# A change to a kernel

A Trainium2 kernel in Tile for eight cores. Each change is traced through the code before it is run; then its result is given, and at the end why.

## The inputs

From the reference program:

~~~python
D_MODEL = 1024
BATCH = 1
SEQ = 512
DEPTH = 1
N_ATTN_HEADS = 8
HEAD_DIM = 64
ATTN_WIDTH = N_ATTN_HEADS * HEAD_DIM
MOBA_BLOCK = 256
MOBA_TOPK = 3
MOBA_Q_BLOCK = 64
N_SGU_GROUPS = 8
SGU_GROUP_DIM = 64
SGU_WIDTH = N_SGU_GROUPS * SGU_GROUP_DIM
SGU_CHUNK = 128
D_FF = 2816
CONV_WIDTH = 3
N_MOD = 6
EPS = 1e-6
IN_WIDTH = 3 * ATTN_WIDTH + 2 * SGU_WIDTH + 2 * D_MODEL
kernel_name = 'hybrid_moba_gmlp_convffn_adaln'
_drawn_inputs = setup_float32
def setup_float32(seed: int = 0) -> dict:
    key = jax.random.key(0)
    ks = jax.random.split(key, 18)
    def nrm(k, shape, scale):
        return jax.random.normal(k, shape, jnp.float32) * scale
    L = DEPTH
    return {
        'x': nrm(ks[0], (BATCH, SEQ, D_MODEL), 1.0),
        'c': nrm(ks[1], (BATCH, D_MODEL), 1.0),
        'w_mod': nrm(ks[2], (L, D_MODEL, N_MOD * D_MODEL), 0.5 * D_MODEL ** -0.5),
        'b_mod': nrm(ks[3], (L, N_MOD * D_MODEL), 0.02),
        'g_mix': 1.0 + nrm(ks[4], (L, D_MODEL), 0.05),
        'w_in': nrm(ks[5], (L, D_MODEL, IN_WIDTH), D_MODEL ** -0.5),
        'g_sgu': 1.0 + nrm(ks[6], (L, SGU_WIDTH), 0.05),
        'w_sgu_s': nrm(ks[7], (L, N_SGU_GROUPS, SGU_CHUNK, SGU_CHUNK), SGU_CHUNK ** -0.5),
        'b_sgu_s': 1.0 + nrm(ks[8], (L, N_SGU_GROUPS, SGU_CHUNK), 0.1),
        'w_attn_br': nrm(ks[9], (L, ATTN_WIDTH, D_MODEL), ATTN_WIDTH ** -0.5),
        'w_sgu_br': nrm(ks[10], (L, SGU_WIDTH, D_MODEL), SGU_WIDTH ** -0.5),
        'w_out': nrm(ks[11], (L, D_MODEL, D_MODEL), D_MODEL ** -0.5),
        'g_ffn': 1.0 + nrm(ks[12], (L, D_MODEL), 0.05),
        'w_up': nrm(ks[13], (L, D_MODEL, 2 * D_FF), D_MODEL ** -0.5),
        'w_conv': nrm(ks[14], (L, CONV_WIDTH, 2 * D_FF), CONV_WIDTH ** -0.5),
        'b_conv': nrm(ks[15], (L, 2 * D_FF), 0.02),
        'w_down': nrm(ks[16], (L, D_FF, D_MODEL), D_FF ** -0.5),
        'g_final': 1.0 + nrm(ks[17], (D_MODEL,), 0.05),
    }
def setup_float32(seed=0):
    import zlib
    import numpy as np
    out = dict(_drawn_inputs(seed))
    spreads = {}
    factors = {'b_mod': 2.904,
     'g_mix': 6.102,
     'g_sgu': 8.0,
     'b_sgu_s': 5.113,
     'g_ffn': 4.069,
     'b_conv': 8.0}
    for name, (base, spread) in spreads.items():
        noise = np.random.default_rng([zlib.crc32(name.encode()), seed]).standard_normal(out[name].shape)
        drawn = base * np.exp(spread * noise) if base else spread * noise
        out[name] = jnp.asarray(drawn.astype(out[name].dtype))
    for name, factor in factors.items():
        out[name] = (out[name] * factor).astype(out[name].dtype)
    return out
def setup_inputs():
    return {k: jnp.asarray(v).astype(jnp.bfloat16) for k, v in setup_float32(0).items()}
~~~

## The kernel

This version passes the check below.

~~~python
import concourse.bass as bass
from concourse.libnrt import PhysicalAddress, get_dma_mask_from_physical, logical_to_physical_core_id
from concourse import mybir
BF = mybir.dt.bfloat16
F32 = mybir.dt.float32
ACT = mybir.ActivationFunctionType
ALU = mybir.AluOpType
AX = mybir.AxisListType
SEQ8 = ("core_a", "core_b", "hbm")
EPS = 1e-6
NEG = -1e30
SYNC = mybir.DependencyInfo(mybir.DependencyClass.Sync, mybir.DependencyReason.DATA)
BLK = [(0, 128), (128, 128), (256, 96)]
def input_shard_spec():
    return {
        "x": (None, SEQ8, None),
        "c": (None, SEQ8),
        "w_mod": (None, SEQ8, None),
        "w_down": (None, SEQ8, None),
        "w_attn_br": (None, None, SEQ8),
        "w_sgu_br": (None, None, SEQ8),
        "w_out": (None, SEQ8, None),
        "g_sgu": (None, SEQ8),
        "w_sgu_s": (None, SEQ8, None, None),
        "b_sgu_s": (None, SEQ8, None),
    }
def kernel(tc, ins, outs):
    nc = tc.nc
    V, S, G, T, P = nc.vector, nc.scalar, nc.gpsimd, nc.tensor, nc.sync
    x, c, w_mod, b_mod, g_mix = ins["x"], ins["c"], ins["w_mod"], ins["b_mod"], ins["g_mix"]
    w_in, g_sgu, w_sgu, b_sgu = ins["w_in"], ins["g_sgu"], ins["w_sgu_s"], ins["b_sgu_s"]
    w_ab, w_sb, w_out, g_ffn = ins["w_attn_br"], ins["w_sgu_br"], ins["w_out"], ins["g_ffn"]
    w_up, w_conv, b_conv, w_down, g_fin = ins["w_up"], ins["w_conv"], ins["b_conv"], ins["w_down"], ins["g_final"]
    out = outs[0]
    from contextlib import ExitStack
    es = ExitStack()
    cp = es.enter_context(tc.sbuf_pool(name="cp", bufs=1))
    psp = es.enter_context(tc.psum_pool(name="psp", bufs=1))
    def sb(shape, dt, name):
        return cp.tile(shape, dt, name=name)
    bank = [0]
    order8 = (5, 6, 2, 4, 3, 0, 1, 7)
    def ps(dt=F32, b=None):
        if b is None:
            b = order8[bank[0] % 8]; bank[0] += 1
        return psp.tile([128, 512 if dt == F32 else 1024], dt, name=f"ps{b}", tag=f"b{b}")
    E = mybir.EngineType
    es.enter_context(tc.manual_schedule(engines={E.PE, E.Activation, E.DVE, E.SP, E.Pool}))
    def gate(load, inst):
        tc.add_manual_dep(load.ins, inst.ins.name, SYNC, reason="keep the DMA queues free for the exchange")
        return load
    c_sb = sb([128, 1], BF, "c_sb")
    x_sb = sb([64, 1024], BF, "x_sb")
    wmod = sb([128, 6144], BF, "wmod")
    vec_sb = sb([48, 128], BF, "vec_sb")
    gmx_sb = sb([8, 128], BF, "gmx_sb")
    gff_sb = sb([8, 128], BF, "gff_sb")
    win = sb([128, 8, 576], BF, "win")
    P.dma_start(out=x_sb[:], in_=x[0, :, :])
    S.dma_start(out=c_sb[:], in_=c[0, :].rearrange("(p o) -> p o", o=1))
    S.preload_act_table(ACT.Abs_reciprocal_sqrt)
    P.dma_start(out=wmod[:, 0:2048], in_=w_mod[0, :, 0:2048])
    S.dma_start(out=vec_sb[:], in_=b_mod[0, :].rearrange("(j p) -> j p", p=128))
    pid = nc.sync.partition_id()
    def load_win(dst, col, n):
        return P.dma_start(out=win[:, :, dst:dst + n],
                           in_=w_in[0, :, bass.ds(pid * n + col, n)].rearrange("(c p) n -> p c n", p=128))
    load_win(0, 0, 64)
    load_win(64, 512, 64)
    P.dma_start(out=gmx_sb[:], in_=g_mix[0, :].rearrange("(j p) -> j p", p=128))
    idf = sb([128, 128], F32, "idf")
    idb = sb([128, 128], BF, "idb")
    ones = sb([128, 128], BF, "ones")
    zer = sb([128, 512], BF, "zer")
    mskN = sb([128, 128], BF, "mskN")
    mskT = sb([128, 128], BF, "mskT")
    tri = sb([128, 128], BF, "tri")
    mhalf = sb([128, 4], F32, "mhalf")
    epsT = sb([128, 1], F32, "epsT")
    qT = sb([128, 512], BF, "qT"); kT = sb([128, 512], BF, "kT")
    vaug = sb([128, 4, 65], BF, "vaug")
    m16 = sb([128, 16], F32, "m16")
    esel = sb([128, 2, 32], BF, "esel")
    pair = sb([128, 128], F32, "pair")
    G.memset(idf[:], 0.0)
    G.affine_select(out=idf[:], in_=idf[:], compare_op=ALU.not_equal, fill=1.0, base=0, pattern=[[-1, 128]], channel_multiplier=1)
    V.memset(zer[:], 0.0)
    V.memset(ones[:], 1.0)
    V.memset(mhalf[:], -0.5)
    V.memset(epsT[:], EPS)
    G.memset(mskN[:], 0.0)
    G.affine_select(out=mskN[:], in_=mskN[:], compare_op=ALU.is_ge, fill=NEG, base=0, pattern=[[-1, 128]], channel_multiplier=1)
    G.memset(mskT[:], 0.0)
    G.affine_select(out=mskT[:], in_=mskT[:], compare_op=ALU.is_ge, fill=NEG, base=0, pattern=[[1, 128]], channel_multiplier=-1)
    G.memset(tri[:], 1.0)
    G.affine_select(out=tri[:], in_=tri[:], compare_op=ALU.is_ge, fill=0.0, base=0, pattern=[[1, 128]], channel_multiplier=-1)
    def warm(n):
        pwm = ps()
        for _ in range(n):
            T.matmul(pwm[:], lhsT=zer[:, 0:128], rhs=zer[:], start=True, stop=True, skip_group_check=True)
    modA_s = sb([128, 16], F32, "modA_s"); modA_d = sb([128, 8, 16], F32, "modA_d")
    modM_s = sb([128, 24], F32, "modM_s"); modM_d = sb([128, 8, 24], F32, "modM_d")
    modG_s = sb([1, 1024], BF, "modG_s"); modG_d = sb([8, 1024], BF, "modG_d")
    xn_s = [sb([128, 256], BF, f"xn_s{i}") for i in range(2)]
    xn_d = [sb([128, 8, 256], BF, f"xn_d{i}") for i in range(2)]
    ss_s = sb([128, 4], F32, "ss_s"); ss_d = sb([128, 8, 4], F32, "ss_d")
    gt_s = sb([128, 2, 512], BF, "gt_s")
    at_s = [sb([128, 256], BF, f"at_s{i}") for i in range(2)]
    at_d = [sb([128, 8, 256], BF, f"at_d{i}") for i in range(2)]
    z_s = [sb([128, 1024], BF, f"z_s{i}") for i in range(4)]
    z_d = [sb([128, 1024], BF, f"z_d{i}") for i in range(4)]
    h2_s = [sb([128, 256], BF, f"h2_s{i}") for i in range(2)]
    h2_d = [sb([128, 8, 256], BF, f"h2_d{i}") for i in range(2)]
    y_s = [sb([128, 1024], BF, f"y_s{i}") for i in range(4)]
    y_d = [sb([128, 1024], BF, f"y_d{i}") for i in range(4)]
    o_s = [sb([128, 256], BF, f"o_s{i}") for i in range(2)]
    o_d = [sb([128, 8, 256], BF, f"o_d{i}") for i in range(2)]
    for t in o_d:
        V.memset(t[:], 0.0)
    cc = es.enter_context(tc.collective(
        replica_groups=[list(range(8))], sems=23,
        shared_outs=[t[:] for t in (modA_d, modM_d, modG_d, *xn_d, ss_d, *at_d, *z_d, *h2_d, *y_d, *o_d)]))
    nsem = [0]
    def gather(d, s, pat="R p f -> S p R f"):
        sem = cc.sems[nsem[0]]; nsem[0] += 1
        inc = cc.remote_dma_broadcast_einops(d, s, remote_sem=sem, repeat=pat)
        cc.wait_inc(sem, inc, acquire=[d])
    def a2a(d, s, pat="R p (S s) -> S p R s"):
        sem = cc.sems[nsem[0]]; nsem[0] += 1
        inc = cc.remote_dma_broadcast_einops(d, s, remote_sem=sem, rearrange=pat)
        cc.wait_inc(sem, inc, acquire=[d])
    sqx = sb([64, 1024], BF, "sqx"); ssx = sb([64, 2], F32, "ssx"); rsx = sb([64, 1], F32, "rsx")
    tnh = sb([128, 1], F32, "tnh"); chalf = sb([128, 1], F32, "chalf"); cact = sb([128, 1], BF, "cact")
    warm(9)
    V.tensor_scalar(chalf[:], c_sb[:], 0.5, None, ALU.mult)
    V.scalar_tensor_tensor(sqx[:, 512:1024], x_sb[:, 512:1024], 1.0 / 1024, x_sb[:, 512:1024], ALU.mult, ALU.mult, accum_out=ssx[:, 1:2])
    S.activation(sqx[:, 0:512], x_sb[:, 0:512], ACT.Square, scale=1.0 / 32, accum_out=ssx[:, 0:1])
    ssq = sb([64, 1], F32, "ssq")
    V.tensor_tensor(ssq[:], ssx[:, 0:1], ssx[:, 1:2], ALU.add)
    V.tensor_copy(idb[:], idf[:])
    S.activation(rsx[:], ssq[:], ACT.Abs_reciprocal_sqrt, bias=epsT[0:64])
    S.preload_act_table(ACT.Gelu_apprx_tanh)
    S.activation(tnh[:], c_sb[:], ACT.Tanh, scale=0.5)
    xn = sb([64, 1024], BF, "xn")
    def mod_mm(j0, n, pm=None):
        pm = pm or ps()
        for j in range(n):
            T.matmul(pm[:, j:j + 1], lhsT=wmod[:, (j0 + j) * 128:(j0 + j + 1) * 128], rhs=cact[:],
                     start=(j == 0), stop=True, skip_group_check=True)
        return pm
    vec = sb([128, 56], F32, "vec")
    b8 = sb([128, 48], F32, "b8")
    vt = ps(BF)
    T.transpose(vt[:, 0:48], vec_sb[:], idb[0:48, 0:48])
    pt = [ps(BF) for _ in range(2)]
    for h in range(2):
        V.tensor_scalar(xn[:, 512 * h:512 * h + 512], x_sb[:, 512 * h:512 * h + 512], rsx[:], None, ALU.mult)
        for k in range(4):
            kk = 4 * h + k
            T.transpose(pt[h][:, k * 64:k * 64 + 64], xn[:, kk * 128:kk * 128 + 128], idb[0:64, 0:64])
    warm(2)
    V.tensor_copy(xn_s[0][:], pt[0][:, 0:256])
    last_xn = V.tensor_copy(xn_s[1][:], pt[1][:, 0:256])
    V.scalar_tensor_tensor(cact[:], tnh[:], 1.0, chalf[:], ALU.add, ALU.mult)
    V.tensor_copy(vec[:, 0:48], vt[:, 0:48])
    V.tensor_scalar(b8[:], vec[:, 0:48], 0.125, None, ALU.mult)
    pmA = mod_mm(0, 16)
    last_modA = V.tensor_tensor(modA_s[:], pmA[:, 0:16], b8[:, 0:16], ALU.add)
    gather(xn_d[0][:], xn_s[0][:])
    gather(modA_d[:], modA_s[:])
    gather(xn_d[1][:], xn_s[1][:])
    mA = sb([128, 16], F32, "mA")
    mMF = sb([128, 24], F32, "mMF")
    mM = mMF[:, 0:8]; mF = mMF[:, 8:24]
    wbr = sb([128, 8, 128], BF, "wbr")
    wo = sb([128, 1024], BF, "wo")
    cv = sb([8, 352], BF, "cv")
    gate(load_win(128, 2048, 64), last_modA)
    load_win(192, 1536, 64)
    load_win(256, 1024, 64)
    load_win(320, 2560, 128)
    load_win(448, 3584, 128)
    wsg = sb([128, 128], BF, "wsg")
    bsg = sb([128, 1], BF, "bsg")
    gsg = sb([128, 64], BF, "gsg")
    P.dma_start(out=wsg[:], in_=w_sgu[0, 0, :, :])
    P.dma_start(out=bsg[:], in_=b_sgu[0, 0, :].rearrange("(p o) -> p o", o=1))
    P.dma_start(out=gsg[:], in_=g_sgu[0:1, :].broadcast_to([128, 64]))
    P.dma_start(out=gff_sb[:], in_=g_ffn[0, :].rearrange("(j p) -> j p", p=128))
    load_mod = lambda j0, n: P.dma_start(out=wmod[:, 128 * j0:128 * (j0 + n)], in_=w_mod[0, :, 128 * j0:128 * (j0 + n)])
    def load_wbr(i, w):
        return P.dma_start(out=wbr[64 * i:64 * i + 64], in_=w[0, :, :].rearrange("(r p) n -> p r n", p=64))
    load_wbr(0, w_ab)
    load_mod = lambda j0, n: P.dma_start(out=wmod[:, 128 * j0:128 * (j0 + n)], in_=w_mod[0, :, 128 * j0:128 * (j0 + n)])
    bgf = sb([1, 1024], BF, "bgf")
    eighth = sb([1, 1], BF, "eighth")
    pt2 = ps(BF)
    for k in range(8):
        T.transpose(pt2[:, k * 64:k * 64 + 64], x_sb[:, k * 128:k * 128 + 128], idb[0:64, 0:64])
    pg1 = ps(BF)
    T.transpose(pg1[:, 0:8], gmx_sb[:], idb[0:8, 0:8])
    V.tensor_copy(vec[:, 48:56], pg1[:, 0:8])
    xT = sb([128, 8, 64], F32, "xT")
    S.activation(xT[:].rearrange("p a b -> p (a b)"), pt2[:, 0:512], ACT.Copy)
    V.memset(qT[64:128, :], 0.0)
    V.memset(kT[64:128, :], 0.0)
    V.memset(vaug[:], 1.0)
    V.tensor_reduce(mA[:], modA_d[:].rearrange("p r f -> p f r"), AX.X, ALU.add)
    A1 = sb([128, 8], F32, "A1")
    V.scalar_tensor_tensor(A1[:], mA[:, 8:16], 1.0, vec[:, 48:56], ALU.add, ALU.mult)
    hT = sb([128, 8, 512], BF, "hT")
    for k in range(8):
        xnv = xn_d[k // 4][:].rearrange("p r (c s) -> p c r s", c=4)[:, k % 4]
        hk = hT[:, k].rearrange("p (r s) -> p r s", r=8)
        if k in (2, 5):
            S.activation(hk, xnv, ACT.Identity, scale=A1[:, k:k + 1], bias=mA[:, k:k + 1])
        else:
            V.tensor_scalar(hk, xnv, A1[:, k:k + 1], mA[:, k:k + 1], ALU.mult, ALU.add)
    warm(7)
    pq = ps(b=0); pk = ps(b=1)
    for i, k in enumerate((0, 1, 2, 3, 4, 6, 5, 7)):
        T.matmul(pq[0:64, :], lhsT=win[:, k, 0:64], rhs=hT[:, k], start=(i == 0), stop=(i == 7))
        T.matmul(pk[64:128, :], lhsT=win[:, k, 64:128], rhs=hT[:, k], start=(i == 0), stop=(i == 7))
    S.activation(qT[0:64, :], pq[0:64, :], ACT.Copy, scale=0.125)
    V.tensor_copy(kT[0:64, :], pk[64:128, :])
    def nat(p, t, w, c0, n, st):
        for k in range(8):
            T.matmul(p[:, w:w + n], lhsT=hT[:, k, t * 128:t * 128 + 128], rhs=win[:, k, c0:c0 + n],
                     start=(k == 0 and st), stop=(k == 7), skip_group_check=True)
    gvu = sb([128, 4, 128], F32, "gvu")
    sqv = sb([128, 4, 64], F32, "sqv")
    negm = sb([128, 4], F32, "negm")
    dg = sb([128, 512], BF, "dg")
    wsgT = sb([128, 128], BF, "wsgT")
    gff = sb([128, 8], F32, "gff")
    cvT = sb([128, 3, 8], F32, "cvT")
    PT = [sb([128, 384], BF, "PT0"), sb([128, 4, 256], BF, "PT1")]
    ssr = sb([128, 4], F32, "ssr"); rsv = sb([128, 4], F32, "rsv")
    vsn = sb([128, 4, 64], BF, "vsn")
    comb = sb([128, 4, 128], BF, "comb")
    rec = sb([128, 4, 1], F32, "rec")
    def score(i, b):
        p = ps(b=b)
        n = (i + 1) * 128
        T.matmul(p[:, 0:n], lhsT=qT[:, i * 128:n], rhs=kT[:, 0:n], start=True, stop=False, skip_group_check=True)
        T.matmul(p[:, i * 128:n], lhsT=idb[:], rhs=mskN[:], start=False, stop=True, skip_group_check=True)
        return p
    def row_max(i, p):
        V.tensor_reduce(negm[:, i:i + 1], p[:, 0:(i + 1) * 128], AX.X, ALU.max, negate=True)
    def diag(i):
        V.tensor_scalar(dg[:, i * 128:i * 128 + 128], idb[:], negm[:, i:i + 1], None, ALU.mult)
    def square(t):
        return V.scalar_tensor_tensor(sqv[:, t], gvu[:, t, 0:64], 1.0, gvu[:, t, 0:64], ALU.mult, ALU.mult, accum_out=ss_s[:, t:t + 1])
    def score_T(p, o, kt, c0, first):
        c0 = max(c0, kt * 128)
        n = (256 if c0 < 256 else 512) - c0
        T.matmul(p[:, o:o + n], lhsT=kT[:, kt * 128:kt * 128 + 128], rhs=qT[:, c0:c0 + n], start=first, stop=False, skip_group_check=True)
        T.matmul(p[:, o:o + n], lhsT=ones[:], rhs=dg[:, c0:c0 + n], start=False, stop=kt * 128 < c0, skip_group_check=True)
        if c0 == kt * 128:
            T.matmul(p[:, o:o + 128], lhsT=idb[:], rhs=mskT[:], start=False, stop=True, skip_group_check=True)
    pv = [ps(b=2), ps(b=5)]
    pS = {}
    for u in range(2):
        for t in range(2):
            nat(pv[u], 2 * u + t, t * 128, 128, 128, t == 0)
        for i, b in (((1, 3), (0, 4)), ((3, 6), (2, 7)))[u]:
            pS[i] = score(i, b)
    for u in range(2):
        S.activation(gvu[:, 2 * u:2 * u + 2], pv[u][:, 0:256].rearrange("p (t n) -> p t n", t=2), ACT.Gelu_apprx_tanh)
    S.preload_act_table(ACT.Exp)
    row_max(1, pS[1]); row_max(0, pS[0])
    diag(1); diag(0)
    for t in range(4):
        last_ss = square(t)
    gather(ss_d[:], ss_s[:])
    gate(load_wbr(1, w_sb), last_ss)
    load_mod(16, 24)
    row_max(3, pS[3]); row_max(2, pS[2])
    diag(3); diag(2)
    pT0 = ps(b=3)
    score_T(pT0, 0, 0, 0, True)
    score_T(pT0, 256, 1, 0, False)
    S.activation(PT[0][:], pT0[:, 0:384], ACT.Exp)
    pvv = ps(b=0)
    for t in range(4):
        nat(pvv, t, t * 64, 256, 64, t == 0)
    V.tensor_reduce(ssr[:], ss_d[:].rearrange("p r f -> p f r"), AX.X, ALU.add)
    V.tensor_scalar(ssr[:], ssr[:], 1.0 / 512, EPS, ALU.mult, ALU.add)
    G.tensor_tensor(rsv[:], ssr[:], mhalf[:], ALU.pow)
    V.tensor_copy(vaug[:, :, 0:64], pvv[:, 0:256].rearrange("p (t n) -> p t n", t=4))
    pg = [ps(b=2), ps(b=4)]
    def gate_mm(g, ks):
        for k in ks:
            T.matmul(pg[g][:], lhsT=win[:, k, 320 + 128 * g:448 + 128 * g], rhs=hT[:, k], start=(k == 0), stop=(k == 7))
    gate_mm(0, range(0, 2))
    pT1 = [ps(b=5), ps(b=6)]
    for kt in range(4):
        score_T(pT1[kt // 2], 256 * (kt % 2), kt, 256, kt % 2 == 0)
    S.activation(PT[1][:, 0:2].rearrange("p a b -> p (a b)"), pT1[0][:], ACT.Exp)
    S.activation(PT[1][:, 2:4].rearrange("p a b -> p (a b)")[:, 0:384], pT1[1][:, 0:384], ACT.Exp)
    pw = ps(BF, b=1)
    T.transpose(pw[:, 0:128], wsg[:], idb[:])
    T.transpose(pw[:, 128:136], gff_sb[:], idb[0:8, 0:8])
    V.tensor_tensor(wsgT[:], pw[:, 0:128], tri[:], ALU.mult)
    V.tensor_copy(gff[:], pw[:, 128:136])
    def keysT(i, kt):
        if i < 2:
            o = 256 * kt + 128 * (i - kt)
            return PT[0][:, o:o + 128]
        o = 128 * (i - max(kt, 2))
        return PT[1][:, kt, o:o + 128]
    po = [ps(b=7), ps(b=1)]
    pmx = [ps(b=3), ps(b=5)]
    psg = [ps(BF, b=0), ps(BF, b=6)]
    pov = [p[:, 0:130].rearrange("p (t n) -> p t n", t=2) for p in po]
    ts = [slice(0, 2), slice(2, 4)]
    def values(u):
        for j in range(2):
            i = 2 * u + j
            for kt in range(i + 1):
                T.matmul(po[u][:, j * 65:j * 65 + 65], lhsT=keysT(i, kt), rhs=vaug[:, kt],
                         start=(j == 0 and kt == 0), stop=(kt == i), skip_group_check=True)
    def head(u):
        V.reciprocal(rec[:, ts[u]], pov[u][:, :, 64:65])
        V.tensor_tensor(comb[:, ts[u], 0:64], pov[u][:, :, 0:64], rec[:, ts[u]].broadcast_to([128, 2, 64]), ALU.mult)
    def sgu_norm(u):
        for t in range(2 * u, 2 * u + 2):
            V.scalar_tensor_tensor(vsn[:, t], gvu[:, t, 0:64], rsv[:, t:t + 1], gsg[:], ALU.mult, ALU.mult)
    def sgu_mix(u):
        T.matmul(pmx[u][:, 0:128], lhsT=wsgT[:], rhs=vsn[:, ts[u]].rearrange("p t n -> p (t n)"), start=True, stop=True)
    def sgu_out(u):
        V.scalar_tensor_tensor(comb[:, ts[u], 64:128], pmx[u][:, 0:128].rearrange("p (t n) -> p t n", t=2), bsg[:], gvu[:, ts[u], 64:128], ALU.add, ALU.mult)
    def flip(u):
        for j in range(2):
            T.transpose(psg[u][:, j * 128:j * 128 + 128], comb[:, 2 * u + j], idb[:])
    values(0); head(0)
    gate_mm(0, range(2, 5))
    sgu_norm(0); sgu_mix(0); sgu_norm(1); sgu_out(0)
    values(1); head(1)
    gate_mm(0, range(5, 6))
    flip(0)
    S.activation(at_s[0][:], psg[0][:, 0:256], ACT.Copy, scale=0.5)
    gather(at_d[0][:], at_s[0][:])
    gate_mm(0, range(6, 7))
    sgu_mix(1); sgu_out(1)
    gate_mm(0, range(7, 8))
    flip(1)
    last_at = S.activation(at_s[1][:], psg[1][:, 0:256], ACT.Copy, scale=0.5)
    gather(at_d[1][:], at_s[1][:])
    S.activation(gt_s[:, 0], pg[0][:], ACT.Tanh, scale=0.5)
    gate_mm(1, range(0, 3))
    gate_mm(1, range(3, 8))
    S.activation(gt_s[:, 1], pg[1][:], ACT.Tanh, scale=0.5)
    S.preload_act_table(ACT.Abs_reciprocal_sqrt)
    pmM = mod_mm(16, 24, ps(b=5))
    V.tensor_tensor(modM_s[:], pmM[:, 0:24], b8[:, 16:40], ALU.add)
    gather(modM_d[:], modM_s[:])
    V.memset(esel[:], 0.0)
    V.memset(eighth[:], 0.125)
    V.tensor_reduce(m16[:], idb[:].rearrange("p (r i) -> p i r", i=16), AX.X, ALU.add)
    V.tensor_reduce(pair[:, 0:32], idf[:].rearrange("p (r i) -> p i r", i=32), AX.X, ALU.add)
    for u in range(2):
        V.tensor_copy(esel[:, u, 16 * u:16 * u + 16], m16[:])
    for u in range(1, 4):
        V.tensor_copy(pair[:, 32 * u:32 * u + 32], pair[:, 0:32])
    wup = sb([128, 8, 704], BF, "wup")
    wdn = sb([128, 3, 1024], BF, "wdn")
    gfb = sb([128, 256], BF, "gfb")
    def load_wup(kh, h):
        return P.dma_start(out=wup[:, 4 * kh:4 * kh + 4, 352 * h:352 * h + 352],
                           in_=w_up[0, 512 * kh:512 * kh + 512, bass.ds(pid * 352 + 2816 * h, 352)].rearrange("(c p) n -> p c n", p=128))
    gate(P.dma_start(out=wo[:], in_=w_out[0, :, :]), last_at)
    load_mod(40, 8)
    P.dma_start(out=bgf[:], in_=b_mod[0:1, 5120:6144])
    for h in range(2):
        P.dma_start(out=cv[4 * h:4 * h + 3, :], in_=w_conv[0, :, bass.ds(pid * 352 + 2816 * h, 352)])
        P.dma_start(out=cv[4 * h + 3:4 * h + 4, :], in_=b_conv[0:1, bass.ds(pid * 352 + 2816 * h, 352)])
    load_wup(0, 0)
    load_wup(0, 1)
    load_wup(1, 0)
    mT = sb([128, 512], BF, "mT")
    A2 = sb([128, 8], F32, "A2")
    m1 = [sb([128, 256], BF, f"m1{u}") for u in range(2)]
    m2 = [sb([128, 256], BF, f"m2{u}") for u in range(2)]
    for u in range(2):
        pa = ps(b=(3, 1)[u]); pb = ps(b=(0, 7)[u])
        for r in range(8):
            T.matmul(pa[:, 0:256], lhsT=wbr[0:64, r], rhs=at_d[u][0:64, r], start=(r == 0), stop=(r == 7))
            T.matmul(pb[:, 0:256], lhsT=wbr[64:128, r], rhs=at_d[u][64:128, r], start=(r == 0), stop=(r == 7))
        cs = slice(256 * u, 256 * u + 256)
        V.scalar_tensor_tensor(m1[u][:], gt_s[:, 0, cs], 1.0, pa[:, 0:256], ALU.add, ALU.mult)
        V.scalar_tensor_tensor(m2[u][:], gt_s[:, 1, cs], 1.0, pb[:, 0:256], ALU.add, ALU.mult)
        rows = lambda a: a[:].rearrange("p (r t i) -> p r t i", t=4, i=16)
        V.tensor_tensor(mT[:].rearrange("p (t r i) -> p r t i", t=4, i=16)[:, 4 * u:4 * u + 4], rows(m1[u]), rows(m2[u]), ALU.add)
    V.tensor_reduce(mMF[:], modM_d[:].rearrange("p r f -> p f r"), AX.X, ALU.add)
    V.scalar_tensor_tensor(A2[:], mF[:, 8:16], 1.0, gff[:], ALU.add, ALU.mult)
    for t in range(4):
        for h in range(2):
            pz = ps()
            T.matmul(pz[:], lhsT=mT[:, 128 * t:128 * t + 128], rhs=wo[:, 512 * h:512 * h + 512], start=True, stop=True)
            dst = z_s[t][:, 512 * h:512 * h + 512]
            if h:
                last_z = V.tensor_copy(dst, pz[:])
            else:
                S.activation(dst, pz[:], ACT.Copy)
        a2a(z_d[t][:], z_s[t][:], "R (S i) f -> S (R i) f")
    gate(load_wup(1, 1), last_z)
    P.dma_start(out=wdn[:, 0], in_=w_down[0, 0:128, :])
    pgr = [ps() for _ in range(2)]
    for h in range(2):
        T.matmul(pgr[h][0:1, :], lhsT=cact[:], rhs=wmod[:, 5120 + 512 * h:5632 + 512 * h], start=True, stop=False)
        T.matmul(pgr[h][0:1, :], lhsT=eighth[:], rhs=bgf[:, 512 * h:512 * h + 512], start=False, stop=True)
        S.activation(modG_s[:, 512 * h:512 * h + 512], pgr[h][0:1, :], ACT.Copy)
    gather(modG_d[:], modG_s[:], "R p f -> S (R p) f")
    x2 = sb([128, 8, 64], F32, "x2")
    xg = sb([128, 2, 8, 32], F32, "xg")
    sq2 = sb([128, 2, 8, 32], BF, "sq2")
    x2A = sb([128, 2, 8, 32], F32, "x2A")
    h2t = sb([128, 2, 8, 32], F32, "h2t")
    rs2 = sb([128, 2, 32], F32, "rs2")
    pc = ps(BF)
    for b, (o, n) in enumerate(BLK):
        T.transpose(pc[0:n, b * 8:b * 8 + 8], cv[:, o:o + n], idb[0:8, 0:8])
    S.activation(cvT[:, 0:2].rearrange("p b f -> p (b f)"), pc[:, 0:16], ACT.Copy)
    S.activation(cvT[0:96, 2], pc[0:96, 16:24], ACT.Copy)
    cols = lambda v: v.unsqueeze(2).broadcast_to([128, 8, 32])
    sl2 = [slice(0, 32), slice(32, 64)]
    def sums(a):
        pw2 = ps()
        for t in range(2):
            for cb in range(8):
                T.matmul(pw2[:, cb * 32 + 16 * t:cb * 32 + 16 * t + 16], lhsT=z_d[2 * a + t][:, cb * 128:cb * 128 + 128],
                         rhs=esel[:, 0, 0:16], start=(t == 0 and cb == 0), stop=(t == 1), skip_group_check=True)
        V.tensor_tensor(xg[:, a], pw2[:, 0:256].rearrange("p (c s) -> p c s", c=8), cols(mM), ALU.mult)
        V.tensor_tensor(x2[:, :, sl2[a]], xg[:, a], xT[:, :, sl2[a]], ALU.add)
        S.activation(sq2[:, a], x2[:, :, sl2[a]], ACT.Square)
    def scaled(a):
        V.tensor_tensor(x2A[:, a], x2[:, :, sl2[a]], cols(A2), ALU.mult)
    def sumsq(a):
        pss = ps()
        for b in range(8):
            T.matmul(pss[:, 0:32], lhsT=ones[:], rhs=sq2[:, a, b], start=(b == 0), stop=(b == 7))
        S.activation(rs2[:, a], pss[:, 0:32], ACT.Abs_reciprocal_sqrt, scale=1.0 / 1024, bias=epsT[:])
    def normed(a):
        V.tensor_tensor(h2t[:, a], x2A[:, a], rs2[:, a].unsqueeze(1).broadcast_to([128, 8, 32]), ALU.mult)
        inst = V.tensor_tensor(h2_s[a][:].rearrange("p (c s) -> p c s", c=8), h2t[:, a], cols(mF[:, 0:8]), ALU.add)
        gather(h2_d[a][:], h2_s[a][:])
        return inst
    sums(0); scaled(0)
    warm(2)
    sums(1)
    sumsq(0)
    normed(0)
    warm(2)
    scaled(1); sumsq(1)
    last_h2 = normed(1)
    S.preload_act_table(ACT.Silu)
    gbc = sb([128, 1024], BF, "gbc")
    wdg = sb([128, 3, 1024], BF, "wdg")
    pgb = [ps() for _ in range(2)]
    for h in range(2):
        T.matmul(pgb[h][:], lhsT=ones[0:8, :], rhs=modG_d[:, 512 * h:512 * h + 512], start=True, stop=True)
        S.activation(gbc[:, 512 * h:512 * h + 512], pgb[h][:], ACT.Copy)
    warm(5)
    gate(P.dma_start(out=wdn[:, 1], in_=w_down[0, 128:256, :]), last_h2)
    P.dma_start(out=wdn[0:96, 2], in_=w_down[0, 256:352, :])
    for q in range(4):
        P.dma_start(out=gfb[32 * q:32 * q + 32, :], in_=g_fin[256 * q:256 * q + 256].rearrange("(o n) -> o n", o=1).broadcast_to([32, 256]))
    def fold_gate(b):
        n = BLK[b][1]
        V.tensor_tensor(wdg[0:n, b], wdn[0:n, b], gbc[0:n], ALU.mult)
    hv = [h[:].rearrange("p r (c s) -> p c r s", c=8) for h in h2_d]
    ff = [sb([128, 512], BF, f"ff{b}") for b in range(3)]
    ta = [[sb([128, 512], F32, f"t{b}{g}") for g in range(2)] for b in range(2)]
    sl = [sb([128, 512], F32, f"sl{b}") for b in range(2)]
    def up(pu, b, g, a):
        o, n = BLK[b]
        w = lambda k: wup[:, k, 352 * g + o:352 * g + o + n]
        half = lambda a: pu[0:n].rearrange("p (r a s) -> p a r s", r=8, a=2)[:, a]
        for a in ((0, 1) if a is None else (a,)):
            for k in range(8):
                T.matmul(half(a), lhsT=w(k), rhs=hv[a][:, k], start=(k == 0), stop=(k == 7), skip_group_check=True)
    def conv(pu, b, g):
        o, n = BLK[b]
        tt = ta[b % 2][g]
        w = lambda i: cvT[0:n, b, 4 * g + i:4 * g + i + 1]
        S.activation(tt[0:n], pu[0:n], ACT.Identity, scale=w(2), bias=w(3))
        V.scalar_tensor_tensor(tt[0:n, 1:], pu[0:n, 0:511], w(1), tt[0:n, 1:], ALU.mult, ALU.add)
        V.scalar_tensor_tensor(tt[0:n, 2:], pu[0:n, 0:510], w(0), tt[0:n, 2:], ALU.mult, ALU.add)
    def glu(b):
        n = BLK[b][1]
        S.activation(sl[b % 2][0:n], ta[b % 2][0][0:n], ACT.Silu)
        rows = lambda a: a.rearrange("p (r t i) -> p r t i", t=4, i=16)
        (V if b == 2 else G).tensor_tensor(ff[b][0:n].rearrange("p (t r i) -> p r t i", t=4, i=16), rows(sl[b % 2][0:n]), rows(ta[b % 2][1][0:n]), ALU.mult)
    for b in range(3):
        pus = [ps() for _ in range(2)]
        if b == 0:
            for g in range(2):
                up(pus[g], b, g, 0)
        for g in range(2):
            up(pus[g], b, g, 1 if b == 0 else None)
            conv(pus[g], b, g)
            if g == 1 - b // 2:
                fold_gate(b)
        glu(b)
    S.preload_act_table(ACT.Abs_reciprocal_sqrt)
    def down(py, t, h, bs):
        for b in bs:
            n = BLK[b][1]
            T.matmul(py[:], lhsT=ff[b][0:n, 128 * t:128 * t + 128],
                     rhs=wdg[0:n, b, 512 * h:512 * h + 512], start=(b == 0), stop=(b == 2))
    order = [(t, h) for t in range(4) for h in range(2)]
    pys = {}
    for t, h in order[0:6]:
        pys[t, h] = ps()
        down(pys[t, h], t, h, (0, 1))
    pF = []
    def residual(a):
        pF.append(ps())
        for cb in range(8):
            hp = 32 * (cb // 2)
            T.matmul(pF[a][hp:hp + 32, (cb % 2) * 128:(cb % 2) * 128 + 128], lhsT=x2[:, cb, 32 * a:32 * a + 32], rhs=idf[:],
                     start=(cb % 2 == 0), stop=False, skip_group_check=True)
    residual(0)
    residual(1)
    for t, h in order:
        if (t, h) not in pys:
            pys[t, h] = ps()
            down(pys[t, h], t, h, (0, 1))
        down(pys[t, h], t, h, (2,))
        dst = y_s[t][:, 512 * h:512 * h + 512]
        if h:
            V.tensor_copy(dst, pys[t, h][:])
        else:
            S.activation(dst, pys[t, h][:], ACT.Copy)
        if h:
            a2a(y_d[t][:], y_s[t][:], "R (S i) f -> S (R i) f")
    rs3 = [sb([128, 1], F32, f"rs3{a}") for a in range(2)]
    ss3 = [sb([128, 1], F32, f"ss3{a}") for a in range(2)]
    sq3 = sb([128, 256], BF, "sq3")
    for a in range(2):
        for u in range(2):
            for q in range(4):
                T.matmul(pF[a][32 * q:32 * q + 32, 0:256], lhsT=esel[:, u], rhs=y_d[2 * a + u][:, 256 * q:256 * q + 256],
                         start=False, stop=(u == 1), skip_group_check=True)
        S.activation(sq3[:], pF[a][:, 0:256], ACT.Square, accum_out=ss3[a][:])
        pz = ps()
        T.matmul(pz[:, 0:1], lhsT=pair[:], rhs=ss3[a][:], start=True, stop=True)
        S.activation(rs3[a][:], pz[:, 0:1], ACT.Abs_reciprocal_sqrt, scale=1.0 / 1024, bias=epsT[:])
        V.scalar_tensor_tensor(o_s[a][:], pF[a][:, 0:256], rs3[a][:], gfb[:], ALU.mult, ALU.mult)
    def route(arm, a, b):
        base = arm.logical - arm.logical % 8
        src, dst = (logical_to_physical_core_id(base + q, arm.node_id_4) for q in (a, b))
        mask = get_dma_mask_from_physical(src, dst)
        return PhysicalAddress.from_phys(dst, node_id=arm.node_id_4), mask, bin(mask).count("1")
    osem = cc.sems[nsem[0]:nsem[0] + 2]
    for arm in tc.SwitchCoreId([E.Pool], n=128):
        r = arm.logical % 8
        to, mask, _ = route(arm, r, 0)
        for j in range(2):
            cc.remote_dma(o_d[j][:, r], o_s[j][:], remote_sem=osem[j], pid=to.pnc, routing_id=to.rid, dma_engine_mask=mask)
        if r == 0:
            total = sum(route(arm, q, 0)[2] for q in range(8))
            for j in range(2):
                cc.wait_inc(osem[j], total, acquire=[o_d[j][:]])
    ov = out[0].rearrange("(r a s) (q n) -> a q s r n", r=8, a=2, q=4)
    for a in range(2):
        for q in range(4):
            (P if q % 2 else S).dma_start(out=ov[a, q], in_=o_d[a][32 * q:32 * q + 32])
    es.close()
~~~

## The check

Each version is built for the chip and then run in the instruction-level simulator with its race detector on. The run must end, and the outputs must be finite and agree with the reference within bounds. A version can fail by a data race, a semaphore race, a deadlock, NaN or inf, wrong values, a read of memory that it has not written, or a refusal by the build. The simulator fills memory that was never written with NaN and refuses most reads of bytes that still belong to an earlier tile. Tile gives a tile its slot at its first write; tiles of one tag take their slots in the order in which the code first writes them, while other ready work may be reordered; a deadlock over slots is found when the kernel is built.

## Change 1, to the kernel above

~~~diff
--- before.py
+++ after.py
@@ -38,11 +38,10 @@
     psp = es.enter_context(tc.psum_pool(name="psp", bufs=1))
     def sb(shape, dt, name):
         return cp.tile(shape, dt, name=name)
-    bank = [0]
-    order8 = (5, 6, 2, 4, 3, 0, 1, 7)
+    banks = [5, 6, 2, 4, 3, 0, 1, 7]
     def ps(dt=F32, b=None):
         if b is None:
-            b = order8[bank[0] % 8]; bank[0] += 1
+            b = banks.pop(0); banks.append(b)
         return psp.tile([128, 512 if dt == F32 else 1024], dt, name=f"ps{b}", tag=f"b{b}")
     E = mybir.EngineType
     es.enter_context(tc.manual_schedule(engines={E.PE, E.Activation, E.DVE, E.SP, E.Pool}))
@@ -288,21 +287,16 @@
     V.tensor_scalar(ssr[:], ssr[:], 1.0 / 512, EPS, ALU.mult, ALU.add)
     G.tensor_tensor(rsv[:], ssr[:], mhalf[:], ALU.pow)
     V.tensor_copy(vaug[:, :, 0:64], pvv[:, 0:256].rearrange("p (t n) -> p t n", t=4))
+    pw = ps(BF, b=1)
+    T.transpose(pw[:, 0:128], wsg[:], idb[:])
+    T.transpose(pw[:, 128:136], gff_sb[:], idb[0:8, 0:8])
+    V.tensor_tensor(wsgT[:], pw[:, 0:128], tri[:], ALU.mult)
+    V.tensor_copy(gff[:], pw[:, 128:136])
     pg = [ps(b=2), ps(b=4)]
     def gate_mm(g, ks):
         for k in ks:
             T.matmul(pg[g][:], lhsT=win[:, k, 320 + 128 * g:448 + 128 * g], rhs=hT[:, k], start=(k == 0), stop=(k == 7))
     gate_mm(0, range(0, 2))
-    pT1 = [ps(b=5), ps(b=6)]
-    for kt in range(4):
-        score_T(pT1[kt // 2], 256 * (kt % 2), kt, 256, kt % 2 == 0)
-    S.activation(PT[1][:, 0:2].rearrange("p a b -> p (a b)"), pT1[0][:], ACT.Exp)
-    S.activation(PT[1][:, 2:4].rearrange("p a b -> p (a b)")[:, 0:384], pT1[1][:, 0:384], ACT.Exp)
-    pw = ps(BF, b=1)
-    T.transpose(pw[:, 0:128], wsg[:], idb[:])
-    T.transpose(pw[:, 128:136], gff_sb[:], idb[0:8, 0:8])
-    V.tensor_tensor(wsgT[:], pw[:, 0:128], tri[:], ALU.mult)
-    V.tensor_copy(gff[:], pw[:, 128:136])
     def keysT(i, kt):
         if i < 2:
             o = 256 * kt + 128 * (i - kt)
@@ -333,28 +327,29 @@
     def flip(u):
         for j in range(2):
             T.transpose(psg[u][:, j * 128:j * 128 + 128], comb[:, 2 * u + j], idb[:])
-    values(0); head(0)
-    gate_mm(0, range(2, 5))
-    sgu_norm(0); sgu_mix(0); sgu_norm(1); sgu_out(0)
-    values(1); head(1)
-    gate_mm(0, range(5, 6))
+    values(0)
+    pT1 = [ps(b=5), ps(b=6)]
+    for kt in range(4):
+        score_T(pT1[kt // 2], 256 * (kt % 2), kt, 256, kt % 2 == 0)
+    S.activation(PT[1][:, 0:2].rearrange("p a b -> p (a b)"), pT1[0][:], ACT.Exp)
+    S.activation(PT[1][:, 2:4].rearrange("p a b -> p (a b)")[:, 0:384], pT1[1][:, 0:384], ACT.Exp)
+    head(0); sgu_norm(0); sgu_mix(0); sgu_norm(1); sgu_out(0)
+    gate_mm(0, range(2, 4))
+    sgu_mix(1); sgu_out(1)
     flip(0)
     S.activation(at_s[0][:], psg[0][:, 0:256], ACT.Copy, scale=0.5)
     gather(at_d[0][:], at_s[0][:])
-    gate_mm(0, range(6, 7))
-    sgu_mix(1); sgu_out(1)
-    gate_mm(0, range(7, 8))
+    values(1); head(1)
+    gate_mm(0, range(4, 6))
     flip(1)
     last_at = S.activation(at_s[1][:], psg[1][:, 0:256], ACT.Copy, scale=0.5)
     gather(at_d[1][:], at_s[1][:])
+    gate_mm(0, range(6, 8))
     S.activation(gt_s[:, 0], pg[0][:], ACT.Tanh, scale=0.5)
     gate_mm(1, range(0, 3))
     gate_mm(1, range(3, 8))
     S.activation(gt_s[:, 1], pg[1][:], ACT.Tanh, scale=0.5)
     S.preload_act_table(ACT.Abs_reciprocal_sqrt)
-    pmM = mod_mm(16, 24, ps(b=5))
-    V.tensor_tensor(modM_s[:], pmM[:, 0:24], b8[:, 16:40], ALU.add)
-    gather(modM_d[:], modM_s[:])
     V.memset(esel[:], 0.0)
     V.memset(eighth[:], 0.125)
     V.tensor_reduce(m16[:], idb[:].rearrange("p (r i) -> p i r", i=16), AX.X, ALU.add)
@@ -392,8 +387,9 @@
         V.scalar_tensor_tensor(m2[u][:], gt_s[:, 1, cs], 1.0, pb[:, 0:256], ALU.add, ALU.mult)
         rows = lambda a: a[:].rearrange("p (r t i) -> p r t i", t=4, i=16)
         V.tensor_tensor(mT[:].rearrange("p (t r i) -> p r t i", t=4, i=16)[:, 4 * u:4 * u + 4], rows(m1[u]), rows(m2[u]), ALU.add)
-    V.tensor_reduce(mMF[:], modM_d[:].rearrange("p r f -> p f r"), AX.X, ALU.add)
-    V.scalar_tensor_tensor(A2[:], mF[:, 8:16], 1.0, gff[:], ALU.add, ALU.mult)
+    pmM = mod_mm(16, 24, ps(b=5))
+    V.tensor_tensor(modM_s[:], pmM[:, 0:24], b8[:, 16:40], ALU.add)
+    gather(modM_d[:], modM_s[:])
     for t in range(4):
         for h in range(2):
             pz = ps()
@@ -406,6 +402,8 @@
         a2a(z_d[t][:], z_s[t][:], "R (S i) f -> S (R i) f")
     gate(load_wup(1, 1), last_z)
     P.dma_start(out=wdn[:, 0], in_=w_down[0, 0:128, :])
+    V.tensor_reduce(mMF[:], modM_d[:].rearrange("p r f -> p f r"), AX.X, ALU.add)
+    V.scalar_tensor_tensor(A2[:], mF[:, 8:16], 1.0, gff[:], ALU.add, ALU.mult)
     pgr = [ps() for _ in range(2)]
     for h in range(2):
         T.matmul(pgr[h][0:1, :], lhsT=cact[:], rhs=wmod[:, 5120 + 512 * h:5632 + 512 * h], start=True, stop=False)
@@ -433,6 +431,7 @@
                          rhs=esel[:, 0, 0:16], start=(t == 0 and cb == 0), stop=(t == 1), skip_group_check=True)
         V.tensor_tensor(xg[:, a], pw2[:, 0:256].rearrange("p (c s) -> p c s", c=8), cols(mM), ALU.mult)
         V.tensor_tensor(x2[:, :, sl2[a]], xg[:, a], xT[:, :, sl2[a]], ALU.add)
+    def sq(a):
         S.activation(sq2[:, a], x2[:, :, sl2[a]], ACT.Square)
     def scaled(a):
         V.tensor_tensor(x2A[:, a], x2[:, :, sl2[a]], cols(A2), ALU.mult)
@@ -446,15 +445,25 @@
         inst = V.tensor_tensor(h2_s[a][:].rearrange("p (c s) -> p c s", c=8), h2t[:, a], cols(mF[:, 0:8]), ALU.add)
         gather(h2_d[a][:], h2_s[a][:])
         return inst
-    sums(0); scaled(0)
+    sums(0); sq(0); scaled(0)
     warm(2)
     sums(1)
-    sumsq(0)
+    sumsq(0); sq(1)
     normed(0)
-    warm(2)
+    warm(1)
     scaled(1); sumsq(1)
     last_h2 = normed(1)
     S.preload_act_table(ACT.Silu)
+    pF = []
+    def residual(a):
+        pF.append(ps())
+        for cb in range(8):
+            hp = 32 * (cb // 2)
+            T.matmul(pF[a][hp:hp + 32, (cb % 2) * 128:(cb % 2) * 128 + 128], lhsT=x2[:, cb, 32 * a:32 * a + 32], rhs=idf[:],
+                     start=(cb % 2 == 0), stop=False, skip_group_check=True)
+    residual(0)
+    residual(1)
+    del banks[-2:]
     gbc = sb([128, 1024], BF, "gbc")
     wdg = sb([128, 3, 1024], BF, "wdg")
     pgb = [ps() for _ in range(2)]
@@ -514,15 +523,6 @@
     for t, h in order[0:6]:
         pys[t, h] = ps()
         down(pys[t, h], t, h, (0, 1))
-    pF = []
-    def residual(a):
-        pF.append(ps())
-        for cb in range(8):
-            hp = 32 * (cb // 2)
-            T.matmul(pF[a][hp:hp + 32, (cb % 2) * 128:(cb % 2) * 128 + 128], lhsT=x2[:, cb, 32 * a:32 * a + 32], rhs=idf[:],
-                     start=(cb % 2 == 0), stop=False, skip_group_check=True)
-    residual(0)
-    residual(1)
     for t, h in order:
         if (t, h) not in pys:
             pys[t, h] = ps()
~~~

### Trace

1. The hunks, in order.
 - `banks` list with pop/append replaces `order8` and a counter.
 - `pw` (tag b1) and its copies into `wsgT` and `gff` move ahead of `pg`; `pT1` (b5, b6) leaves that place.
 - `values(0)` now precedes the `pT1` scores and their Exp; heads, mixes, flips and gate ranges are reordered (b0–b7, `comb`, `vsn`, `at_s`).
 - `pmM` (b5), `modM_s` and the `modM_d` gather move after `mT`; the `mMF` and `A2` reads move after the z exchanges.
 - `sq(a)` is split from `sums(a)`; the second `warm(2)` becomes `warm(1)`.
 - `residual` and `pF` move before `pgb`, then `del banks[-2:]`; the old copy is removed.

2. Rotation before the deletion. Popping the head and appending it is the same cycle 5,6,2,4,3,0,1,7. Calls: warm(9)=5, vt=6, pt=2 and 4, warm(2)=3, pmA=0, pt2=1, pg1=7, warm(7)=5. The list is then [6,2,4,3,0,1,7,5]. Calls with `b=` leave it alone. This closes as identical to the counter.

3. `pw` on b1. The earlier b1 tile is `pk`, read by `V.tensor_copy(kT[0:64, :], pk[64:128, :])`, long before. Could the earlier transposes wait for a load held behind a gate? `wsg` and `gff_sb` are issued on SP after the gate on `last_modA` and before the gate on `last_ss`; neither depends on `pw`. `tri` is written by Pool at the start. The b1 successor is `po[1]`, first written in `values(1)`, after both V copies of `pw` in code.

4. Does `pmx[1]`, whose `ps(b=5)` call now stands above that of `pT1[0]`, break b5? Slots go by first write. The writes run: `pv[1]` (read by Gelu), `pT1[0]` in the score loop, `pmx[1]` in `sgu_mix(1)`, `pmM`. Each predecessor's reader precedes the next write in code: the Exp of `pT1[0]`, then `sgu_out(1)`. On b6: `pS[3]` (row_max), `pT1[1]`, then `psg[1]` in `flip(1)`, after the second Exp. On b0: `pvv`, read by the vaug copy, then `psg[0]`. On b3: `pT0`, read by Exp, then `pmx[0]`. On b7: `pS[2]`, then `po[0]`. No reversal of first writes appears.

5. A cycle between the engines in that region? PE order: values(0), scores, sgu_mix(0), gate 2–3, sgu_mix(1), flip(0), values(1), gate 4–5, flip(1), gate 6–7. V order: head(0), sgu_norm(0), sgu_norm(1), sgu_out(0), sgu_out(1), head(1). ACT order: Exp, Exp, at_s[0], at_s[1], Tanh.
 - values(0) needs `PT[0]`, whose Exp is earlier on ACT, and `vaug`.
 - sgu_mix(1) needs `vsn[2:4]`, written by sgu_norm(1), earlier on V, and b5 freed by the first Exp.
 - flip(0) needs `comb[0:2]` from head(0) and sgu_out(0); both are ahead of head(1) on V.
 - values(1) needs `PT[1]`; both Exps precede at_s[0] on ACT, so at_s[0], waiting for flip(0), does not block them.
 - flip(1) needs sgu_out(1) and head(1).
 Every wait points backwards in code, so no cycle forms.

6. Data in `PT[1]`. For kt=2, o=0 and n=256; for kt=3, o=256, c0=384, n=128, so 384 columns are written and 384 exponentiated. `keysT(3,3)` reads row 3 columns 0:128, `keysT(3,2)` row 2 columns 128:256, `keysT(2,0)` row 0 columns 0:128: all written. `dg` columns 256:512 come from diag(3) and diag(2), earlier. The gate ranges 0–2, 2–4, 4–6, 6–8 cover k=0..7 once with start at 0, and Tanh follows k=7.

7. The late `modM`. Call order of exchanges stays xn0, modA, xn1, ss, at0, at1, modM, z0–z3, modG, h2 twice, y0–y3: 18 semaphores, and `osem` takes two, 20 of 23. Indices are unchanged. `pmM` reads `wmod` columns 2048:5120, loaded by `load_mod(16, 24)`; `load_mod(40, 8)` writes 5120:6144, disjoint. Could a wait for modM on Pool hold back something modM needs? It needs PE, V and arrivals sent before it; the z copies come later and feed nothing in modM on any core. `mMF` is reduced after `gather` with `acquire=[d]`, and its first users, `cols(mM)` and `cols(A2)`, come after the moved reduce. `gff` is written in step 3. The source `modM_s` is written once.

8. Banks from z on. `pa`/`pb` take 3,0 then 1,7, whose earlier readers (sgu_out(0), at_s[0], both heads) precede. The eight `pz` take 6,2,4,3,0,1,7,5; the last follows the V read of `pmM` on b5. Then pgr=6,2; pc=4; sums(0)=3; warm=0; sums(1)=1; sumsq(0)=7; warm(1)=5; sumsq(1)=6; pF=2,4. The list is [3,0,1,7,5,6,2,4], so `del banks[-2:]` removes exactly 2 and 4.

9. Can anything overwrite `pF` while it is held? The remaining ring is 3,0,1,7,5,6: pgb=3,0; warm(5)=1; pus=7,5 / 6,3 / 0,1; pys=7,5,6,3,0,1; then (3,0)=7, (3,1)=5; final pz=6 and 3. No later call passes `b=`. Accumulation: each 32-row quadrant gets start at even cb, the odd cb fills columns 128:256 with clear bits, and the y matmuls add with `start=False`. The Trainium skill's PSUM page says a clearing matmul affects only its own bank and written quadrants, and a matmul without it adds where the bit is set; banks 2 and 4 see no further clear.

10. A deadlock? pys on b0 and b1 wait for the conv reads of the last pus, which need `up(...)` matmuls earlier on PE and V/ACT/Pool work not needing pys. (3,0) on b7 waits for the ACT copy of pys[0,0], and (3,1) on b5 for the V copy of pys[0,1]; both copies follow completed `down(..., (2,))` calls earlier in the loop. Final pz on 6 and 3 follow the copies of pys[1,0] and pys[1,1]. No cycle.

11. `sq` split. ACT order is sq(0), rs2(0), sq(1), rs2(1). PE sumsq(0) needs sq(0) only; sumsq(1) comes after sq(1) in code. V finishes sums(1) before normed(0). `residual` reads `x2` in both halves, both written by then, and `idf`, and `x2` is never rewritten.

12. Weighing. No race, unwritten read, semaphore shift or cycle emerged. The riskiest new access is `pF` held in banks 2 and 4 through the whole feed-forward phase, closed by `del banks[-2:]` removing exactly those two. Next is b5 shared by `pT1[0]`, `pmx[1]` and `pmM`, closed by first-write order. The forecast is a pass.

Verdict before the run: it passes the check (chance of passing: 92 in 100).

### Result

The version passed the check.

## Why change 1 passed

A near version deadlocked:

~~~text
concourse.bass_interp.DeadlockException: Deadlock detected!
Tile ps2_874 (needed by I-894, InstMatmult from kernel.py::491) is waiting for a slot of tag 'b2' of pool 'psp' (bufs=1); all of that tag's slots are held by ps2_783.
If the tiles on a line above must be live at the same time, raise bufs= for their tag or give some of them another tag.
Core 0, ins I-895, InstMatmult from kernel.py::491 deadlocked waiting for instruction I-894, InstMatmult from kernel.py::491 to start in instruction I-895
Core 0, ins I-896, InstMatmult from kernel.py::491 deadlocked waiting for instruction I-895, InstMatmult from kernel.py::491 to start in instruction I-896
[cut]
~~~

From that version to this one:

~~~diff
--- before.py
+++ after.py
@@ -39,9 +39,8 @@
     def sb(shape, dt, name):
         return cp.tile(shape, dt, name=name)
-    bank = [0]
-    order8 = (5, 6, 2, 4, 3, 0, 1, 7)
+    banks = [5, 6, 2, 4, 3, 0, 1, 7]
     def ps(dt=F32, b=None):
         if b is None:
-            b = order8[bank[0] % 8]; bank[0] += 1
+            b = banks.pop(0); banks.append(b)
         return psp.tile([128, 512 if dt == F32 else 1024], dt, name=f"ps{b}", tag=f"b{b}")
     E = mybir.EngineType
@@ -465,4 +464,5 @@
     residual(0)
     residual(1)
+    del banks[-2:]
     gbc = sb([128, 1024], BF, "gbc")
     wdg = sb([128, 3, 1024], BF, "wdg")
~~~

The change moves `residual(0)` and `residual(1)` ahead of the feed-forward phase, so `pF[0]` and `pF[1]` hold PSUM slots until `o_s[a]` is computed from them, after the y exchanges. The rotation gives them banks 2 and 4, and the list is then [3, 0, 1, 7, 5, 6, 2, 4].

`del banks[-2:]` removes exactly 2 and 4. The six remaining banks serve `pgb` (3, 0), `warm(5)` (1), `pus` (7, 5, then 6, 3, then 0, 1), `pys` and the last `pz` (6, 3). None of these waits for a slot that `pF` holds, and no later call passes `b=`.

The near version keeps the eight-bank counter and has no deletion. Recounted, its `pus` for b=1 are banks 6 and 2. The message has a tile of tag 'b2' waiting while `ps2_783` holds the slot. The message names no variable, but counted on from the second hunk's header its line 491 is the matmul in `up`, so the waiter is the second of those `pus`, and the tile of that tag before it is `pF[0]`. `pF[0]` can only be freed after `y_d` arrives, which needs the down matmuls, and those need that `up`: a cycle found by the builder, so no program existed.

The rule comes from the code and the message: with `bufs=1`, a tag has one slot, freed only after the last access to the tile that holds it. Before the change, `residual` stood after the up phase, so `pF` was not yet held while `pus` were written.

The trace in hindsight. The forecast was right, and for the right cause. Steps 8 and 9 decided it: recounted, `pF` does land on 2 and 4, the list ends in those two, and the later calls take 3, 0, 1, 7, 5, 6 only. Step 10 rightly closes the smaller ring.

Step 7 has two harmless slips. Its question about "a wait for modM on Pool" has a false premise: `cc.wait_inc`, as called here, only declares the coming count and holds no engine, and this core's later reads and writes of `modM_d` wait for it. The other is "its first users, `cols(mM)` and `cols(A2)`". The first reader of `mMF` is the `A2` computation through `mF[:, 8:16]`, and `cols(A2)` reads `A2`. That reader also follows the reduce.

The pass settles the slot order, at the build, and the simulator's view of the accumulation into `pF`. Nothing ran on a chip. No step rested on left-out lines.

To carry over. When a change makes a PSUM tile live across a phase that takes banks in rotation, recount the rotation to the tile's bank and check that no later call reaches that tag before the tile's last reader.
